# A change to a kernel

A Trainium2 kernel in raw Bass. Each change is traced through the code before it is run; then its result is given, and at the end why.

## The inputs

From the reference program:

~~~python
D_MODEL = 1024
BATCH = 1
SEQ = 512
DEPTH = 2
D_CONV = D_MODEL
CONV_WIDTH = 3
RET_HEADS = 4
RET_QK_DIM = 128
RET_V_DIM = 256
RET_QK = RET_HEADS * RET_QK_DIM
RET_V = RET_HEADS * RET_V_DIM
CHUNK = 128
ROPE_BASE = 10000.0
D_FF = 4 * D_MODEL
EPS = 1e-6
MAX_START = 1024
IN_SIZES = (D_CONV, D_CONV, D_CONV, RET_QK, RET_QK, RET_V, RET_V, D_MODEL, D_MODEL)
D_IN = 3 * D_CONV + 2 * RET_QK + 2 * RET_V + 2 * D_MODEL
DEPTH_2 = 1
GRID_W = 64
CTX_LEN = 256
N_MIXERS = 2
N_MOD = 6
NORM_EPS = 1e-6
NA_HEADS = 16
NA_HEAD_DIM = D_MODEL // NA_HEADS
NA_WIN_H = 8
NA_WIN_W = 16
HY_FILTER_WIDTH = 64
HY_EMB_DIM = 33
HY_BANDS = (HY_EMB_DIM - 1) // 2
HY_SHORT_WIDTH = 3
HY_DECAY_TARGET = 1e-2
HY_SHORT_DECAY_PCT = 0.3
HY_LONG_DECAY_PCT = 1.5
D_FF_2 = 2816
FFN_CONV_WIDTH = 3
_drawn_inputs = setup_inputs
def setup_inputs(seed=0):
    out = dict(first_inputs(seed))
    for name, value in second_inputs(seed + 1).items():
        if name != "x":
            out[name + "_2"] = value
    return out
def setup_inputs(seed=0):
    import zlib
    import numpy as np
    out = dict(_drawn_inputs(seed))
    spreads = {}
    factors = {'ret_norm': 6.576,
     'norm_final': 2.727,
     'l0_norm1_2': 7.842,
     'l0_na_q_gain_2': 8.0,
     'l0_na_k_gain_2': 8.0,
     'l0_na_rpb_2': 8.0,
     'l0_ffn_conv_b_2': 31.567,
     'l0_norm2_2': 8.0}
    for name, (base, spread) in spreads.items():
        noise = np.random.default_rng([zlib.crc32(name.encode()), seed]).standard_normal(out[name].shape)
        drawn = base * np.exp(spread * noise) if base else spread * noise
        out[name] = __import__('jax').numpy.asarray(drawn.astype(out[name].dtype))
    for name, factor in factors.items():
        out[name] = (out[name] * factor).astype(out[name].dtype)
    return out
~~~

## The kernel

This version passes the check below. Parts that the changes do not touch are left out, as marked.

~~~python
from contextlib import ExitStack
import numpy as np
import concourse.bass as bass
from concourse import mybir
F32 = mybir.dt.float32
F32R = mybir.dt.float32r
I32 = mybir.dt.int32
ACT = mybir.ActivationFunctionType
ALU = mybir.AluOpType
AX_X = mybir.AxisListType.X
P = 128
D = 1024
DT = D // P
S = 512
DEPTH = 2
EPS = 1e-6
RING = 4
BLK = DT * P
LOW_COLS = 2 * P
RH, RQK, RV = 4, 128, 256
TOK = S // P
ROPE_BASE = 10000.0
FF = 4 * D
FF_GROUPS = FF // D
V_WIDE = 512
V_TILES = D // V_WIDE
QK_JOBS = 2 * RH
V_JOBS = RH * RV // P
G_JOBS = RH * RV // P
PAIR_JOBS = 2 * DT
CONV_JOBS = 3 * DT
O_JOBS = DT
# ... lines 33 to 41 stand in the diff
LAYER_JOBS = JOB_FF + FF_GROUPS * FF_GROUP_JOBS
TILE_H = 0
TILE_V = TILE_H + DT
TILE_QK = TILE_V + V_JOBS
TILE_OG = TILE_QK + QK_JOBS
TILE_BZ = TILE_OG + DT
TILE_MIX = TILE_BZ + DT
TILE_H2 = TILE_MIX + DT
TILE_FF = TILE_H2 + DT
LAYER_TILES = TILE_FF + FF_GROUPS * DT
EV_G = 0
EV_RET = EV_G + G_JOBS
EV_MIX = EV_RET + DT
EV_LAYER = EV_MIX + DT
MOD_TILES = 6 * DT
MOD_LAYER = MOD_TILES // DEPTH
MOD_GROUP = MOD_LAYER // FF_GROUPS
MOD_CTX = 2 * DT * MOD_GROUP // MOD_TILES
MOD_REST = MOD_GROUP - MOD_CTX
# ... lines 61 to 63 left out
CTX = 256
# ... lines 65 to 104 left out
PAR_NORM1 = 0
PAR_NORM2 = PAR_NORM1 + DT
PAR_RET = PAR_NORM2 + DT
PAR_CONV = PAR_RET + DT
# ... lines 109 to 116 left out
PAR_BMOD = PAR_CB2 + FF2_T
PAR_BCTX = PAR_BMOD + 2 * MOD_TILES
PAR_FREQ = PAR_BCTX + 4 * DT
PAR_COND = PAR_FREQ + 1
PARAMS = -(-(PAR_COND + 2 * DT) // 8) * 8
HALF_PI = float(np.pi / 2)
PI_LOW = 3.1415925
INV_2PI = float(1.0 / (2.0 * np.pi))
TWO_PI_1 = 6.28125
TWO_PI_2 = 1.9350051879882812e-03
TWO_PI_3 = float(2 * np.pi - 6.28125 - 1.9350051879882812e-03)
ROUND_MAGIC = 12582912.0
def build(nc, x, ctx_in, weights, mod_weights, params, positions, decay, key_mask, rpb, block_ones, ident, out):
# ... lines 130 to 133 left out
    with ctx:
        sem = lambda name: ctx.enter_context(nc.semaphore(name))
        KB = 1024
        base = -(-nc.sbuf_base // 64) * 64
        def at(name, offset, shape, dt=F32):
            return nc.alloc_sbuf_tensor_at(name, [P, *shape], dt, offset=base + offset)
# ... lines 140 to 142 left out
        X = at("X", 0, [DT, S])
        H_hi, H_lo, Hf, Hlf = pair("H", 16 * KB)
        A_hi, A_lo, Af, Alf = pair("A", 48 * KB)
        B_hi, B_lo, Bf, Blf = pair("B", 80 * KB)
        C_hi, C_lo, Cf, Clf = pair("C", 112 * KB)
# ... lines 148 to 150 left out
        decay_sb = at("decay_sb", 192 * KB, [RH, S])
        rope = at("rope", 200 * KB, [2, S])
        par = at("par", 204 * KB, [PARAMS])
        ones = at("ones", 204 * KB + 4 * PARAMS, [P])
        mod = at("mod", 204 * KB + 4 * PARAMS + 512, [2 * MOD_TILES])
        cond = at("cond", 204 * KB + 4 * PARAMS + 512 + 8 * MOD_TILES, [DT, 2])
        eps = at("eps", 204 * KB + 4 * PARAMS + 512 + 8 * MOD_TILES + 64, [1])
        small = at("small", 204 * KB + 4 * PARAMS + 512 + 8 * MOD_TILES + 96, [8])
        mod_ctx = at("mod_ctx", 204 * KB + 4 * PARAMS + 512 + 8 * MOD_TILES + 320, [4 * DT])
# ... lines 160 to 165 stand in the diff
        SQUARES = (2, 0)
        ctx_acc = at("ctx_acc", 106 * KB, [MOD_CTX, P])
        mod_w = at("mod_w", 80 * KB, [MOD_GROUP, BLK])
        ST = at("ST", 112 * KB, [3, 2, S], F32R)
        st_tmp = at("st_tmp", 124 * KB, [2, S])
        V_hi = at("V_hi", 80 * KB, [TOK, RH * RV], F32R)
        V_lo = at("V_lo", 96 * KB, [TOK, RH * RV], F32R)
        z_pos = at("z_pos", 124 * KB, [S], I32)
# ... lines 174 to 202 left out
        gains = at("gains", 204 * KB + 4 * PARAMS + 512 + 8 * MOD_TILES + 128, [3 * DT + 8])
        stat = at("stat", 204 * KB + 4 * PARAMS + 512 + 8 * MOD_TILES + 256, [12])
        MIN, SUM, INV, IDLE = 0, 2, 4, 6
        CTX_BANK, SUM_BANK, SCORE_BANKS, TURN_BANK, OUT_BANK = 2, 3, (4, 5), 6, 7
# ... lines 207 to 213 stand in the diff
        jobs_done = sem("jobs_done")
        bank_free = sem("bank_free")
        tiles_ready = sem("tiles_ready")
        ev_ready = sem("ev_ready")
        ss_ready = sem("ss_ready")
        ms_ready = sem("ms_ready")
        rt_ready = sem("rt_ready")
# ... lines 221 to 224 left out
        pv_done = sem("pv_done")
        o_copied = sem("o_copied")
        var_ready = sem("var_ready")
        dev_ready = sem("dev_ready")
# ... lines 229 to 235 stand in the diff
        xn_squared = sem("xn_squared")
        par_loaded = sem("par_loaded")
        decay_loaded = sem("decay_loaded")
        angles_ready = sem("angles_ready")
# ... lines 240 to 275 left out
        def vector(which, m=0, who=0):
# ... lines 277 to 280 left out
        def all_of(which, who=0):
# ... lines 282 to 298 left out
        def _(sp):
# ... lines 300 to 329 left out
            for m in range(DT):
                sp.wait_ge(bank_free, ROUNDS * RING - DT + RING + m + 1)
# ... lines 332 to 374 left out
        def _(pe):
            def product(dst, w, xs, start, stop):
                for a, (l, r) in enumerate(((0, 0), (0, 1), (1, 0))):
                    mm = nc.tensor.matmul(dst, w[l], xs[r], start=start and a == 0, stop=stop and a == 2)
                return mm
            def job(n, q, hi, lo, tiles, kt=DT):
                pe.wait_ge(w_lo_ready, n + 1)
                pe.wait_ge(bank_free, n + 1)
                for k in range(kt):
                    if tiles is not None:
                        pe.wait_ge(tiles_ready, tiles + (k + 1))
# ... lines 386 to 396 stand in the diff
                if by_token:
                    for t in range(TOK):
                        nc.tensor.matmul(ps[:, TOKEN_BANK, 2 * t:2 * t + 2], E[:, SUMSQ, t * P:(t + 1) * P],
                                         ones[:, 0:2], start=True, stop=True)
                nc.tensor.matmul(ps[:, NORM_BANK, :], ones[:, :], E[:, SUMSQ, :], start=True,
                                 stop=True).then_inc(ms_ready, 1)
            def value_jobs(L, n0, tiles):
# ... lines 404 to 410 stand in the diff
                        pe.wait_ge(w_lo_ready, n0 + i * RING + (q + 1))
                        for kk in range(V_TILES):
                            k = q * V_TILES + kk
                            pe.wait_ge(tiles_ready, tiles + (k + 1))
                            for t in range(TOK):
                                mm = product(ps[:, i * TOK + t, :],
                                             (H_hi[:, k, t * P:(t + 1) * P], H_lo[:, k, t * P:(t + 1) * P]),
# ... lines 418 to 427 stand in the diff
                    product(ps[:, RET_BANKS[u % 3], 0:S - j * P], (A_hi[:, RH + h, k_tile], A_lo[:, RH + h, k_tile]),
                            (A_hi[:, h, j * P:S], A_lo[:, h, j * P:S]), True, True).then_inc(sc_ready, 1)
                def values(u):
                    h, j = divmod(u, TOK)
                    pe.wait_ge(st_ready, L * 16 + (u + 1))
                    if j == 0 and h >= 2:
                        pe.wait_ge(o_copied, L * RH + (h - 1))
                    n = S - j * P
                    for t in range(2):
                        v = slice((2 * h + t) * P, (2 * h + t + 1) * P)
                        mm = product(ps[:, O_BANKS[h % 2] + t, j * P:S], (V_hi[:, j, v], V_lo[:, j, v]),
                                     (ST[:, u % 3, 0, 0:n], ST[:, u % 3, 1, 0:n]), j == 0, j == TOK - 1)
                    mm.then_inc(pv_done, 1)
                def variance(h):
                    pe.wait_ge(o_copied, L * RH + (h + 1))
                    if h:
                        pe.wait_ge(dev_ready, L * RH + h)
                    nc.tensor.matmul(ps[:, VAR_BANK, :], ones[:, :], Alf[:, h, :], start=True, stop=False)
# ... lines 446 to 460 stand in the diff
            for L in range(DEPTH):
                n = L * LAYER_JOBS
# ... lines 463 to 477 stand in the diff
                            job(n + JOB_MIX + i * RING + q, q, H_hi, H_lo, tiles + TILE_H)
                        else:
                            job(n + JOB_MIX + i * RING + q, q, B_hi, B_lo, tiles + TILE_BZ)
                jobs(n + JOB_O, O_JOBS, A_hi, A_lo, tiles + TILE_MIX)
                for g in range(FF_GROUPS):
                    hi, lo = ((A_hi, A_lo), (C_hi, C_lo))[g % 2]
                    ng = n + JOB_FF + g * FF_GROUP_JOBS
                    if g == 0:
                        job(ng, 0, H_hi, H_lo, tiles + TILE_H2)
# ... lines 487 to 511 left out
            def dense(T, kind, first, last):
# ... lines 513 to 521 left out
                for k in range(first, last):
                    if T == 0 and kind == "k":
                        pe.wait_ge(tiles_ready, ATT_TILE + (k + 1))
# ... lines 525 to 543 left out
            def head_sums(T, kind):
                pe.wait_ge(sq_ready[kind], T + 1)
                if kind == "kc":
                    dst, src = ps[:, CTX_BANK, CTX:2 * CTX], sq_kc
                    pe.wait_ge(vt_ready, 2 * T)
                elif kind == "k":
                    dst, src = ps[:, SUM_BANK, :], sq_k
                    pe.wait_ge(v_ready, 2 * T)
                else:
                    dst, src = ps[:, SUM_BANK, :], sq_q
                    pe.wait_ge(root_ready["k"], T + 1)
                nc.tensor.matmul(dst, block_sb[:, :], src[:, :], start=True, stop=True).then_inc(sum_ready[kind], 1)
# ... lines 556 to 716 left out
            for g, kt in enumerate(FF2_GROUPS):
                hi, lo = ((A_hi, A_lo), (B_hi, B_lo))[g % 2]
# ... lines 719 to 723 left out
        def _(act):
            act.dma_start(par[:, :], params).then_inc(par_loaded, 16)
            act.dma_start(z_pos[:, :], positions).then_inc(par_loaded, 16)
            def ahead(r, q):
                s = (q + RING - 1) % RING
                m = r if q == 0 else r + 1
                if isinstance(m, int) and m >= ROUNDS:
                    return
                act.wait_ge(w_loaded[s], (m + 1) * 16)
                act.wait_ge(jobs_done, m * RING + (s + 1))
                nc.scalar.activation(w_hi[:, s, :], w_raw[:, s, :], ACT.Copy).then_inc(w_hi_ready, 1)
            def ahead_at(n):
                ahead(n // RING if n % RING == RING - 1 else n // RING - 1, (n + 1) % RING)
            def phase(r0, rounds, epilogue=None, per_body=1):
                with act.Fori(0, rounds // per_body) as i:
                    for s in range(per_body * RING):
                        r, q = r0 + i * per_body + s // RING, s % RING
                        ahead(r, q)
                        if epilogue is not None:
                            epilogue(r, i, s)
            def evacuate(r, q, func, dst):
                act.wait_ge(jobs_done, r * RING + (q + 1 + RING))
                nc.scalar.activation(dst, ps[:, q, :], func).then_inc(ev_ready, 1)
            def gate(r, s, src, dst):
                act.wait_ge(bank_free, r * RING + (s + 1 + RING))
                nc.scalar.activation(dst, src, ACT.Sigmoid).then_inc(ev_ready, 1)
            def gates(dst):
                def epilogue(r, i, s):
                    if s % 2 == 0:
                        gate(r, s, dst[:, s, :], dst[:, s, :])
                return epilogue
            def root(v, dst, by_token=False):
# ... lines 756 to 759 left out
                nc.scalar.activation(dst, ps[:, NORM_BANK, :], ACT.Sqrt, bias=eps[:, :],
                                     scale=1.0 / D).then_inc(rt_ready, 1)
            def stream_high(m, base, L):
                nc.scalar.activation(H_hi[:, m, :], X[:, m, :], ACT.Copy,
                                     scale=par[:, base + L * PAR_LAYER + m:base + L * PAR_LAYER + m + 1]).then_inc(h_high, 1)
            def stream_parts(n, m, base, L, last=False):
                act.wait_ge(bank_free, n + m + RING + 1)
# ... lines 767 to 777 left out
            def high_parts(v, shift):
                for m in range(DT):
                    act.wait_ge(h_scaled, v * DT + (m + 1))
                    nc.scalar.activation(H_hi[:, m, :], Hlf[:, m, :], ACT.Identity,
                                         bias=vector(shift, m)).then_inc(h_high, 1)
            act.wait_ge(par_loaded, 32)
            for j in range(X_PARTS):
                part = slice(j * X_PART, (j + 1) * X_PART)
                act.wait_ge(x_loaded[j], 16)
                for m in range(j * X_PART, (j + 1) * X_PART):
                    stream_high(m, PAR_NORM1, 0)
                if j < RING - 1:
                    first_high(j)
                nc.scalar.activation(Af[:, part, :], X[:, part, :], ACT.Square).then_inc(x_squared, 1)
            nc.scalar.activation(cond[:, :, :], par[:, PAR_COND:PAR_COND + 2 * DT], ACT.Sigmoid).then_inc(cond_sig, 1)
            act.dma_start(decay_sb[:, :, :], decay).then_inc(decay_loaded, 16)
            for L in range(DEPTH):
                r = L * (LAYER_JOBS // RING)
                norm_round(r + JOB_V // RING, 2 * L, True)
                if L == 0:
                    act.wait_ge(angles_ready, 1)
# ... lines 799 to 804 stand in the diff
                        nc.scalar.activation(Clf[:, 2 * h + t, :], ps[:, O_BANKS[h % 2] + t, :], ACT.Copy)
                        sq = nc.scalar.activation(Alf[:, h + RH * t, :], ps[:, O_BANKS[h % 2] + t, :], ACT.Square)
                    sq.then_inc(o_copied, 1)
# ... lines 808 to 817 stand in the diff
                    stream_parts(L * LAYER_JOBS + JOB_O, m, PAR_NORM2, L)
                for g in range(FF_GROUPS):
                    rg = r + (JOB_FF + g * FF_GROUP_JOBS) // RING
                    act.wait_ge(mod_used, L * FF_GROUPS + g + 1)
                    act.dma_start(mod_w[:, :, :], mod_weights[L * FF_GROUPS + g]).then_inc(mod_loaded, 16)
                    if g == 0:
                        norm_round(rg, 2 * L + 1)
                        phase(rg + 1, DT // RING - 1)
                    else:
                        phase(rg, DT // RING)
# ... lines 828 to 848 left out
            nc.scalar.activation(ctx_root[:, :], ps[:, MOD_BANK, 0:CTX], ACT.Sqrt, bias=eps[:, :],
                                 scale=1.0 / D).then_inc(ctx_rt_ready, 1)
# ... lines 851 to 862 left out
            def squares(T, kind):
                src, raw = projected(T, kind)
# ... lines 865 to 870 left out
                nc.scalar.activation(raw, src, ACT.Copy).then_inc(raw_copied[kind], 1)
# ... lines 872 to 947 left out
            for g, kt in enumerate(FF2_GROUPS):
                def gate(r, i, s):
                    if s % 2:
                        return
                    t = s // 2
                    act.wait_ge(jobs_done, r * RING + (s + 1 + RING))
                    nc.scalar.activation(gated[:, t, 1:S + 1], ps[:, s, :], ACT.Copy).then_inc(ev_ready, 1)
                    m = i * 2 + (m0 + t)
                    act.wait_ge(conv_ready, m + 1)
                    nc.scalar.activation(conv[:, t, :], conv[:, t, :], ACT.Gelu,
                                         bias=par[:, bass.ds(m + PAR_CB2, 1)]).then_inc(ev_ready, 1)
# ... lines 959 to 967 left out
        def _(dve):
            fence = dve.drain
            V = nc.vector
            def split(whole, hi, lo, ready=tiles_ready):
# ... lines 972 to 974 left out
                V.tensor_tensor(lo, whole, hi.bitcast(F32), ALU.subtract).then_inc(ready, 1)
            def column(base, L, m=0):
                return par[:, bass.ds(L * PAR_LAYER + m + base, 1)]
            def job_done(r, q):
                dve.wait_ge(jobs_done, r * RING + (q + 1 + RING))
# ... lines 980 to 986 left out
            def stream_low(v, m, gain):
                dve.wait_ge(h_high, v * DT + (m + 1))
                V.scalar_tensor_tensor(out=H_lo[:, m, :], in0=X[:, m, :], scalar=gain(m), in1=H_hi[:, m, :].bitcast(F32),
                                       op0=ALU.mult, op1=ALU.subtract).then_inc(tiles_ready, 1)
# ... lines 991 to 994 left out
            def add_to_stream(r, i, q):
                job_done(r, q)
                m = i * RING + q
                V.tensor_tensor(X[:, m, :], X[:, m, :], ps[:, q, :], ALU.add).then_inc(bank_free, 1)
            def finish_stream(v, m, gain, last=False):
                fence()
                if not last:
                    stream_low(v, m, gain)
                return stream_square(v, m)
            def invert_root(v, by_token=False):
                dve.wait_ge(rt_ready, v + 1)
                if by_token:
                    V.reciprocal(token_rstd[:, :], token_rstd[:, :])
# ... lines 1008 to 1014 stand in the diff
                fence()
# ... lines 1016 to 1054 stand in the diff
            pair_sum(0, 0, 4)
            fence()
            V.tensor_tensor(E[:, SUMSQ, :], Af[:, 0, :], Af[:, 1, :], ALU.add).then_inc(ss_ready, 1)
# ... lines 1058 to 1064 stand in the diff
                invert_root(2 * L, True)
                for i in range(V_JOBS // RING):
                    job_done(r + (JOB_V // RING + i), RING - 1)
                    for t in range(TOK):
                        bank = ps[:, i * TOK + t, :].rearrange("p (h v) -> p h v", v=RV)
                        V.tensor_reduce(small[:, 0:2], bank, AX_X, ALU.add)
# ... lines 1071 to 1073 left out
                        for h in range(2):
                            last = V.tensor_scalar(Cf[:, 0, h * RV:(h + 1) * RV], bank[:, h, :], small[:, 2 + h:3 + h],
                                                   token_rstd[:, 2 * t:2 * t + 1], ALU.add, ALU.mult)
                        if i == 0:
                            last.then_inc(bank_free, 2)
                        cols = slice(i * 512, (i + 1) * 512)
                        split(Cf[:, 0, :], V_hi[:, t, cols], V_lo[:, t, cols])
                    if i == 0:
                        dve.wait_ge(sines_ready, 2)
                        for a in range(2):
# ... lines 1084 to 1090 stand in the diff
                        V.tensor_tensor(Cf[:, 0, :], ps[:, q, :], turns[:, 0, :], ALU.mult)
                        V.tensor_tensor(Cf[half:P, 1, :], ps[0:half, q, :], turns[0:half, 1, :], ALU.mult)
# ... lines 1093 to 1101 stand in the diff
                    dve.wait_ge(sc_ready, L * (RH * TOK) + (u + 1))
                    if u >= 3:
# ... lines 1104 to 1112 stand in the diff
                        if m % 2 == 0:
# ... lines 1114 to 1135 stand in the diff
                        s = 3 * t
# ... lines 1137 to 1164 stand in the diff
                        gate_in(r + JOB_MIX // RING + i, q, Cf[:, q, :])
                        dve.wait_ge(ev_ready, L * EV_LAYER + i * 2 + (EV_MIX + q // 2 + 1))
                        job_done(r + JOB_MIX // RING + i, q + 1)
                        V.tensor_tensor(Cf[:, 4, :], Cf[:, q, :], ps[:, q + 1, :], ALU.mult).then_inc(bank_free, 1)
                        fence()
                        V.tensor_tensor(Alf[:, m, :], Cf[:, 4, :], Alf[:, m, :], ALU.add)
                        split(Alf[:, m, :], A_hi[:, m, :], A_lo[:, m, :])
                gain = lambda m: column(PAR_NORM2 + m, L)
# ... lines 1173 to 1178 left out
                def ff_up(rg, hi, lo, lo_f):
                    with dve.Fori(0, DT // RING) as i:
                        for q in range(RING):
                            m = i * RING + q
                            job_done(rg + i, q)
                            V.tensor_tensor(E[:, q % 2, :], ps[:, q, :], rstd[:, :], ALU.mult).then_inc(bank_free, 1)
# ... lines 1185 to 1214 left out
                for g in range(FF_GROUPS):
                    rg = r + (JOB_FF + g * FF_GROUP_JOBS) // RING
                    ff_up(rg, *((A_hi, A_lo, Alf) if g % 2 == 0 else (C_hi, C_lo, Clf)))
                    ff_down(rg + DT // RING, g)
                dve.wait_ge(mod_used, L * FF_GROUPS + (FF_GROUPS + 1))
                lanes = L * (2 * MOD_LAYER)
                V.tensor_tensor(mod[:, bass.ds(lanes, 2 * MOD_LAYER)], ps[:, MOD_BANK, 0:2 * MOD_LAYER],
# ... lines 1222 to 1228 stand in the diff
                return ap.rearrange("p (c r) -> p c r", r=GRID_H)
            for a, (which, who, gain) in enumerate(((SC1, 0, PAR_N1), (SC1, 1, PAR_N1), (SC2, 0, PAR_N2))):
                fence()
                tiles = MOD_CTX if which < 2 else MOD_REST
                V.scalar_tensor_tensor(out=gains[:, a * DT:(a + 1) * DT].rearrange("p (g s) -> p g s", s=tiles),
                                       in0=all_of(which, who), scalar=1.0,
                                       in1=par[:, gain:gain + DT].rearrange("p (g s) -> p g s", s=tiles),
                                       op0=ALU.add, op1=ALU.mult)
            V.tensor_scalar(gains[:, 3 * DT:3 * DT + 1], par[:, PAR_QG:PAR_QG + 1], -HD ** -0.5, None, ALU.mult)
            dve.wait_ge(rt_ready, 2 * DEPTH + 1)
# ... lines 1239 to 1250 left out
            V.tensor_reduce(ctx_sum[:, :], ctx_sq[:, :, :].rearrange("p k t -> p t k"), AX_X,
                            ALU.add).then_inc(ctx_ss_ready, 1)
            def adaptive(v, gain0, shift, columns_order):
                dve.wait_ge(rt_ready, v + 1)
                V.reciprocal(E[:, ROOT, :], E[:, ROOT, :])
                fence()
                def scaled(m):
                    src, rstd, dst = X[:, m, :], E[:, ROOT, :], Hlf[:, m, :]
                    if columns_order:
                        src, rstd, dst = by_column(src), by_column(rstd), in_columns(dst)
                    V.scalar_tensor_tensor(out=dst, in0=src, scalar=gains[:, gain0 + m:gain0 + m + 1], in1=rstd,
                                           op0=ALU.mult, op1=ALU.mult).then_inc(h_scaled, 1)
                def low(m):
                    dve.wait_ge(h_high, (v - 1) * DT + (m + 1))
                    V.scalar_tensor_tensor(out=H_lo[:, m, :], in0=Hlf[:, m, :], scalar=vector(shift, m),
                                           in1=H_hi[:, m, :].bitcast(F32), op0=ALU.add,
                                           op1=ALU.subtract).then_inc(tiles_ready, 1)
# ... lines 1268 to 1276 left out
            for m in range(DT + 1):
# ... lines 1278 to 1281 left out
                if m:
                    dve.wait_ge(hc_high, m)
                    V.scalar_tensor_tensor(out=HC_lo[:, m - 1, :], in0=HC_lo_f[:, m - 1, :],
                                           scalar=vector(SH1, m - 1, 1), in1=HC_hi[:, m - 1, :].bitcast(F32),
                                           op0=ALU.add, op1=ALU.subtract).then_inc(hc_ready, 1)
# ... lines 1287 to 1306 left out
            def item_split(T, kind):
                whole, hi, lo = item_parts(T, kind)
# ... lines 1309 to 1330 left out
            def values_turned(T, part):
                first, count = 4 * part, 4 - part
                dve.wait_ge(v_mm, 2 * T + part + 1)
                V.tensor_copy(v_sb[:, T % 2, first:first + count, :].rearrange("p a v -> p (a v)"),
                              ps[:, SUM_BANK, 0:count * P]).then_inc(v_ready, 1)
# ... lines 1336 to 1377 left out
            dve.sem_inc(bank_free, ATT_JOBS)
            for i in range(DT // RING):
                for q in range(RING):
                    m = i * RING + q
                    job_done(WO_ROUND + i, q)
                    V.scalar_tensor_tensor(out=by_column(X[:, m, :]), in0=in_columns(ps[:, q, :]), scalar=vector(G1, m),
                                           in1=by_column(X[:, m, :]), op0=ALU.mult, op1=ALU.add).then_inc(bank_free, 1)
# ... lines 1385 to 1390 left out
            for g, kt in enumerate(FF2_GROUPS):
                hi, lo, lo_f = ((A_hi, A_lo, Alf), (B_hi, B_lo, Blf))[g % 2]
                with dve.Fori(0, 2 * kt // RING) as i:
                    for t in range(2):
# ... lines 1395 to 1397 left out
                        dve.wait_ge(ev_ready, m * 2 + (ATT_EV + 1))
# ... lines 1399 to 1403 left out
                        V.scalar_tensor_tensor(out=conv[:, t, :], in0=gated[:, t, 2:S + 2], scalar=col(2),
                                               in1=conv[:, t, :], op0=ALU.mult, op1=ALU.add).then_inc(conv_ready, 1)
                        dve.wait_ge(ev_ready, m * 2 + (ATT_EV + 2))
                        job_done(r + i, 2 * t + 1)
                        k = i * 2 + t
                        V.tensor_tensor(lo_f[:, k, :], conv[:, t, :], ps[:, 2 * t + 1, :], ALU.mult).then_inc(bank_free, 2)
# ... lines 1410 to 1412 left out
                for i in range(DT // RING):
                    for q in range(RING):
                        m = i * RING + q
                        job_done(r + i, q)
                        add = V.scalar_tensor_tensor(out=X[:, m, :], in0=ps[:, q, :], scalar=vector(G2, m),
                                                     in1=X[:, m, :], op0=ALU.mult, op1=ALU.add)
                        add.then_inc(bank_free, 1)
                r += DT // RING
def tiles_of(w):
    k, m = w.shape
    return w.reshape(k // P, P, m // P, P).transpose(2, 1, 0, 3).reshape(m // P, P, k)
def columns(v):
    return np.ascontiguousarray(v.reshape(-1, P).T)
def hybrid_stream(w_in, w_conv_out, w_ret_out, w_o, w_up, w_down):
# ... lines 1427 to 1439 stand in the diff
    return np.concatenate(blocks)
def decay_table():
    log_gamma = np.log1p(-np.exp2(-5.0 - np.arange(RH)))
    rel = np.arange(S)[None, :] - np.arange(P)[:, None]
    t = np.where(rel >= 0, np.exp(log_gamma[:, None, None] * np.maximum(rel, 0)), 0.0) * RQK ** -0.5
    return np.ascontiguousarray(t.transpose(1, 0, 2).astype(np.float32))
def stream_of_features(x):
    return np.ascontiguousarray(x.T.reshape(-1, P, x.shape[0]).transpose(1, 0, 2))
def attention_stream(w_qkv, w_o, w_up, w_down):
    q, k, v = (tiles_of(w_qkv[:, i * D:(i + 1) * D]) for i in range(3))
    up = tiles_of(w_up)
    a, g = up[:FF2_T], up[FF2_T:]
    blocks = []
# ... lines 1453 to 1455 left out
    for kt in FF2_GROUPS:
# ... lines 1457 to 1491 left out
def kernel(**inputs):
# ... lines 1493 to 1495 left out
    blocks = [hybrid_stream(*(a[n][l] for n in ("w_in", "w_conv_out", "w_ret_out", "w_o", "w_up", "w_down")))
# ... lines 1497 to 1520 left out
~~~

## The check

Each version is built for the chip and then run in the instruction-level simulator with its race detector on. The run must end, and the outputs must be finite and agree with the reference within bounds. A version can fail by a data race, a semaphore race, a deadlock, NaN or inf, wrong values, a read of memory that it has not written, or a refusal by the build. The simulator fills memory that was never written with NaN and refuses most reads of bytes that still belong to an earlier tile.

## Change 1, to the kernel above

~~~diff
--- before.py
+++ after.py
@@ -33,9 +33,10 @@
 JOB_V = 0
 JOB_QK = JOB_V + V_JOBS
 JOB_G = JOB_QK + QK_JOBS
-JOB_RET = JOB_G + G_JOBS
-JOB_CONV = JOB_RET + PAIR_JOBS
-JOB_MIX = JOB_CONV + CONV_JOBS
+JOB_CONV = JOB_G + G_JOBS
+JOB_RET = JOB_CONV + CONV_JOBS
+JOB_MIX = JOB_RET + PAIR_JOBS
+EARLY_G = 2
 JOB_O = JOB_MIX + PAIR_JOBS
 JOB_FF = JOB_O + O_JOBS
 FF_GROUP_JOBS = 2 * DT
@@ -160,6 +161,7 @@
         rstd = at("rstd", 207 * KB, [S])
         rstd_sq = at("rstd_sq", 209 * KB, [S])
         token_rstd = at("token_rstd", 211 * KB, [2 * TOK])
+        early = at("early", 212 * KB, [2 * EARLY_G, S])
         turns = at("turns", 128 * KB, [2, S])
         E = at("E", 104 * KB, [4, S])
         ROOT, SUMSQ = 2, 3
@@ -207,7 +209,7 @@
         ps = ctx.enter_context(nc.psum_tensor("ps", [P, 8, 512], F32))
         NORM_BANK, MOD_BANK, TOKEN_BANK = 4, 5, 6
         RET_BANKS, VAR_BANK = (4, 5, 1), 0
-        O_BANKS = (6, 2)
+        O_BANKS = (2, 6)
         w_loaded = [sem(f"w_loaded{q}") for q in range(RING)]
         w_hi_ready = sem("w_hi_ready")
         w_lo_ready = sem("w_lo_ready")
@@ -229,7 +231,7 @@
         x_loaded = [sem(f"x_loaded{j}") for j in range(X_PARTS)]
         x_squared = sem("x_squared")
         sq_done = sem("sq_done")
-        rstd_ready = sem("rstd_ready")
+        mod_read = sem("mod_read")
         ctx_loaded = sem("ctx_loaded")
         ctx_squared = sem("ctx_squared")
         xn_ready = sem("xn_ready")
@@ -386,11 +388,9 @@
                     mm = product(ps[:, q, :], (w_hi[:, q, k * P:(k + 1) * P], w_lo[:, q, k * P:(k + 1) * P]),
                                  (hi[:, k, :], lo[:, k, :]), k == 0, k == kt - 1)
                 mm.then_inc(jobs_done, 1)
-            def jobs(n0, count, hi, lo, tiles, kt=DT, before=None):
+            def jobs(n0, count, hi, lo, tiles, kt=DT):
                 with pe.Fori(0, count // RING) as i:
                     for q in range(RING):
-                        if before is not None and q == 0:
-                            pe.wait_ge(*before)
                         job(n0 + i * RING + q, q, hi, lo, tiles, kt)
             def norm_sum(v, by_token=False):
                 pe.wait_ge(ss_ready, v + 1)
@@ -404,7 +404,9 @@
                 pe.wait_ge(bank_free, n0 + RING)
                 for i in range(V_JOBS // RING):
                     if i == 1:
-                        pe.wait_ge(rstd_ready, L + 1)
+                        pe.wait_ge(rt_ready, 2 * L + 1)
+                        if L:
+                            pe.wait_ge(mod_read, L)
                     for q in range(RING):
                         if i == 0 and q == 2:
                             norm_sum(2 * L, True)
@@ -418,10 +420,15 @@
                                              [w[:, q, kk * V_WIDE:(kk + 1) * V_WIDE] for w in (w_hi, w_lo)],
                                              k == 0, k == DT - 1)
                         mm.then_inc(jobs_done, 1)
-            def attention(L):
-                pe.wait_ge(tiles_ready, L * LAYER_TILES + TILE_OG)
+            def attention(L, n):
+                def g_job(m):
+                    job(n + JOB_G + m, m % RING, H_hi, H_lo, L * LAYER_TILES + TILE_H)
                 def scores(u):
                     h, j = divmod(u, TOK)
+                    if j == 0:
+                        pe.wait_ge(tiles_ready, L * LAYER_TILES + TILE_QK + 2 * (h + 1))
+                    if u == 2:
+                        pe.wait_ge(bank_free, n + JOB_G + EARLY_G + RING)
                     if u >= 3:
                         pe.wait_ge(st_ready, L * 16 + (u - 2))
                     k_tile = slice(j * P, (j + 1) * P)
@@ -446,15 +453,23 @@
                     nc.tensor.matmul(ps[:, VAR_BANK, :], ones[:, :], Alf[:, RH + h, :], start=False,
                                      stop=True).then_inc(var_ready, 1)
                 units = RH * TOK
+                g_job(0)
                 scores(0)
                 scores(1)
+                g_job(1)
                 for u in range(units):
                     if u + 2 < units:
                         scores(u + 2)
                     values(u)
                     if u % TOK == 1 and u > TOK:
                         variance(u // TOK - 1)
+                pe.wait_ge(o_copied, L * RH + (RH - 1))
+                g_job(2)
                 variance(RH - 1)
+                g_job(3)
+                pe.wait_ge(dev_ready, L * RH + RH)
+                for m in range(4, G_JOBS):
+                    g_job(m)
             pe.sem_inc(jobs_done, RING)
             pe.sem_inc(bank_free, RING)
             pe.sem_inc(mod_used, 1)
@@ -463,15 +478,14 @@
                 tiles = L * LAYER_TILES
                 value_jobs(L, n + JOB_V, tiles + TILE_H)
                 jobs(n + JOB_QK, QK_JOBS, H_hi, H_lo, tiles + TILE_H)
-                attention(L)
-                jobs(n + JOB_G, G_JOBS, H_hi, H_lo, tiles + TILE_H, before=(dev_ready, L * RH + RH))
+                attention(L, n)
+                jobs(n + JOB_CONV, CONV_JOBS, H_hi, H_lo, tiles + TILE_H)
                 with pe.Fori(0, PAIR_JOBS // RING) as i:
                     for q in range(RING):
                         if q % 2 == 0:
                             job(n + JOB_RET + i * RING + q, q, H_hi, H_lo, tiles + TILE_H)
                         else:
                             job(n + JOB_RET + i * RING + q, q, C_hi, C_lo, tiles + TILE_OG)
-                jobs(n + JOB_CONV, CONV_JOBS, H_hi, H_lo, tiles + TILE_H)
                 with pe.Fori(0, PAIR_JOBS // RING) as i:
                     for q in range(RING):
                         if q % 2 == 0:
@@ -799,6 +813,9 @@
                     nc.scalar.activation(rope[:, 0, :], Cf[:, 4, :], ACT.Sin).then_inc(sines_ready, 1)
                     nc.scalar.activation(rope[:, 1, :], Cf[:, 5, :], ACT.Sin).then_inc(sines_ready, 1)
                 phase(r + JOB_V // RING + 1, (V_JOBS + QK_JOBS) // RING - 1)
+                for m in range(EARLY_G):
+                    ahead(r + JOB_G // RING, m)
+                    gate(r + JOB_G // RING, m, early[:, m, :], early[:, EARLY_G + m, :])
                 for h in range(RH):
                     act.wait_ge(pv_done, L * (RH * TOK) + TOK * (h + 1))
                     for t in range(2):
@@ -808,10 +825,11 @@
                     act.wait_ge(var_ready, L * RH + (h + 1))
                     nc.scalar.activation(Af[:, h, :], ps[:, VAR_BANK, :], ACT.Sqrt, bias=eps[:, :],
                                          scale=1.0 / RV).then_inc(dev_ready, 1)
-                phase(r + JOB_G // RING, G_JOBS // RING,
-                      lambda r, i, s: gate(r, s, Bf[:, s, :], Bf[:, 4 + s % 2, :]))
-                phase(r + JOB_RET // RING, PAIR_JOBS // RING, gates(Bf))
+                for m in range(EARLY_G, G_JOBS):
+                    ahead(r + (JOB_G + m) // RING, m % RING)
+                    gate(r + (JOB_G + m) // RING, m % RING, Bf[:, m % RING, :], Bf[:, 4 + m % 2, :])
                 phase(r + JOB_CONV // RING, CONV_JOBS // RING)
+                phase(r + JOB_RET // RING, PAIR_JOBS // RING, gates(Af))
                 phase(r + JOB_MIX // RING, PAIR_JOBS // RING, gates(Cf))
                 for m in range(O_JOBS):
                     ahead(r + (JOB_O + m) // RING, m % RING)
@@ -1008,7 +1026,7 @@
                 V.reciprocal(rstd[:, :], rstd[:, :])
                 fence()
                 if by_token:
-                    V.tensor_tensor(rstd_sq[:, :], rstd[:, :], rstd[:, :], ALU.mult).then_inc(rstd_ready, 1)
+                    V.tensor_tensor(rstd_sq[:, :], rstd[:, :], rstd[:, :], ALU.mult)
             V.memset(ones[:, :], 1.0)
             V.memset(eps[:, :], EPS)
             def add_square(m):
@@ -1016,39 +1034,50 @@
                 if m == 0:
                     return V.tensor_copy(E[:, SUMSQ, :], Hf[:, 0, :])
                 return V.tensor_tensor(E[:, SUMSQ, :], E[:, SUMSQ, :], Hf[:, m, :], ALU.add)
+            def rope_angles(which):
+                if which == 0:
+                    V.tensor_copy(Cf[:, 0, :], z_pos[:, :])
+                    fence()
+                    V.tensor_scalar(Cf[:, 0, :], Cf[:, 0, :], par[:, PAR_FREQ:PAR_FREQ + 1], None, ALU.mult)
+                shift = (0.25, 0.0)[which]
+                fence()
+                V.tensor_scalar(Cf[:, 1, :], Cf[:, 0, :], INV_2PI, shift, ALU.mult, ALU.add)
+                fence()
+                V.tensor_scalar(Cf[:, 1, :], Cf[:, 1, :], ROUND_MAGIC, None, ALU.add)
+                fence()
+                V.tensor_scalar(Cf[:, 1, :], Cf[:, 1, :], -ROUND_MAGIC, None, ALU.add)
+                fence()
+                V.scalar_tensor_tensor(out=Cf[:, 2, :], in0=Cf[:, 1, :], scalar=-TWO_PI_1, in1=Cf[:, 0, :],
+                                       op0=ALU.mult, op1=ALU.add)
+                fence()
+                V.scalar_tensor_tensor(out=Cf[:, 3, :], in0=Cf[:, 1, :], scalar=-TWO_PI_2, in1=Cf[:, 2, :],
+                                       op0=ALU.mult, op1=ALU.add)
+                fence()
+                V.scalar_tensor_tensor(out=Cf[:, 2, :], in0=Cf[:, 1, :], scalar=-TWO_PI_3, in1=Cf[:, 3, :],
+                                       op0=ALU.mult, op1=ALU.add)
+                fence()
+                if which == 0:
+                    V.tensor_scalar(Cf[:, 2, :], Cf[:, 2, :], HALF_PI, None, ALU.add)
+                    fence()
+                V.tensor_scalar(Cf[:, 4 + which, :], Cf[:, 2, :], PI_LOW, -PI_LOW, ALU.min, ALU.max)
+                if which == 1:
+                    fence()
+                    V.tensor_scalar(Cf[P // 2:P, 5, :], Cf[P // 2:P, 5, :], -1.0, None, ALU.mult).then_inc(angles_ready, 1)
+            pair_sum = lambda dst, a, b: V.tensor_tensor(Af[:, dst:dst + 2, :], Af[:, a:a + 2, :], Af[:, b:b + 2, :], ALU.add)
+            first_gain = lambda m: column(PAR_NORM1 + m, 0)
             dve.wait_ge(par_loaded, 32)
-            for m in range(DT):
-                stream_low(0, m, lambda m: column(PAR_NORM1 + m, 0))
-            def rope_angles():
-                V.tensor_copy(Cf[:, 0, :], z_pos[:, :])
-                fence()
-                V.tensor_scalar(Cf[:, 0, :], Cf[:, 0, :], par[:, PAR_FREQ:PAR_FREQ + 1], None, ALU.mult)
-                for which, shift in ((0, 0.25), (1, 0.0)):
-                    fence()
-                    V.tensor_scalar(Cf[:, 1, :], Cf[:, 0, :], INV_2PI, shift, ALU.mult, ALU.add)
-                    fence()
-                    V.tensor_scalar(Cf[:, 1, :], Cf[:, 1, :], ROUND_MAGIC, None, ALU.add)
-                    fence()
-                    V.tensor_scalar(Cf[:, 1, :], Cf[:, 1, :], -ROUND_MAGIC, None, ALU.add)
-                    fence()
-                    V.scalar_tensor_tensor(out=Cf[:, 2, :], in0=Cf[:, 1, :], scalar=-TWO_PI_1, in1=Cf[:, 0, :],
-                                           op0=ALU.mult, op1=ALU.add)
-                    fence()
-                    V.scalar_tensor_tensor(out=Cf[:, 3, :], in0=Cf[:, 1, :], scalar=-TWO_PI_2, in1=Cf[:, 2, :],
-                                           op0=ALU.mult, op1=ALU.add)
-                    fence()
-                    V.scalar_tensor_tensor(out=Cf[:, 2, :], in0=Cf[:, 1, :], scalar=-TWO_PI_3, in1=Cf[:, 3, :],
-                                           op0=ALU.mult, op1=ALU.add)
-                    fence()
-                    if which == 0:
-                        V.tensor_scalar(Cf[:, 2, :], Cf[:, 2, :], HALF_PI, None, ALU.add)
-                        fence()
-                    V.tensor_scalar(Cf[:, 4 + which, :], Cf[:, 2, :], PI_LOW, -PI_LOW, ALU.min, ALU.max)
-                fence()
-                V.tensor_scalar(Cf[P // 2:P, 5, :], Cf[P // 2:P, 5, :], -1.0, None, ALU.mult).then_inc(angles_ready, 1)
-            pair_sum = lambda dst, a, b: V.tensor_tensor(Af[:, dst:dst + 2, :], Af[:, a:a + 2, :], Af[:, b:b + 2, :], ALU.add)
+            stream_low(0, 0, first_gain)
+            stream_low(0, 1, first_gain)
+            rope_angles(0)
+            stream_low(0, 2, first_gain)
+            stream_low(0, 3, first_gain)
+            rope_angles(1)
+            stream_low(0, 4, first_gain)
+            stream_low(0, 5, first_gain)
             dve.wait_ge(x_squared, 2)
             pair_sum(0, 0, 2)
+            stream_low(0, 6, first_gain)
+            stream_low(0, 7, first_gain)
             dve.wait_ge(x_squared, X_PARTS)
             pair_sum(4, 4, 6)
             fence()
@@ -1058,7 +1087,6 @@
             for L in range(DEPTH):
                 r = L * (LAYER_JOBS // RING)
                 if L == 0:
-                    rope_angles()
                     dve.wait_ge(cond_sig, 1)
                     V.tensor_tensor(cond[:, :, :].rearrange("p k c -> p (k c)"), cond[:, :, :].rearrange("p k c -> p (k c)"),
                                     par[:, PAR_COND:PAR_COND + 2 * DT], ALU.mult)
@@ -1084,7 +1112,10 @@
                             V.tensor_tensor(turns[:, a, :], rope[:, a, :], rstd[:, :], ALU.mult)
                 fence()
                 dve.wait_ge(decay_loaded, 16)
-                with dve.Fori(0, QK_JOBS // RING) as i:
+                def gate_in(r, q, dst):
+                    job_done(r, q)
+                    V.tensor_tensor(dst, ps[:, q, :], rstd[:, :], ALU.mult).then_inc(bank_free, 1)
+                for i in range(QK_JOBS // RING):
                     for q in range(RING):
                         job_done(r + JOB_QK // RING + i, q)
                         half = P // 2
@@ -1093,9 +1124,11 @@
                         V.tensor_tensor(Cf[0:half, 1, :], ps[half:P, q, :], turns[half:P, 1, :],
                                         ALU.mult).then_inc(bank_free, 1)
                         fence()
-                        m = i * RING + q
+                        m = (q % 2) * RH + (i * RING + q) // 2
                         V.tensor_tensor(Alf[:, m, :], Cf[:, 0, :], Cf[:, 1, :], ALU.add)
                         split(Alf[:, m, :], A_hi[:, m, :], A_lo[:, m, :])
+                for m in range(EARLY_G):
+                    gate_in(r + JOB_G // RING, m, early[:, m, :])
                 for u in range(RH * TOK):
                     h, j = divmod(u, TOK)
                     n = S - j * P
@@ -1104,9 +1137,6 @@
                         dve.wait_ge(pv_done, L * (RH * TOK) + (u - 2))
                     V.tensor_tensor(st_tmp[:, u % 2, 0:n], ps[:, RET_BANKS[u % 3], 0:n], decay_sb[:, h, 0:n], ALU.mult)
                     split(st_tmp[:, u % 2, 0:n], ST[:, u % 3, 0, 0:n], ST[:, u % 3, 1, 0:n], st_ready)
-                def gate_in(r, q, dst):
-                    job_done(r, q)
-                    V.tensor_tensor(dst, ps[:, q, :], rstd[:, :], ALU.mult).then_inc(bank_free, 1)
                 for i in range(G_JOBS // RING):
                     for q in range(RING):
                         m = i * RING + q
@@ -1114,22 +1144,21 @@
                             dve.wait_ge(dev_ready, L * RH + (m // 2 + 1))
                             V.reciprocal(Af[:, m // 2, :], Af[:, m // 2, :])
                             fence()
-                        gate_in(r + JOB_G // RING + i, q, Bf[:, q, :])
+                        raw, gate = Bf[:, q, :], Bf[:, 4 + q % 2, :]
+                        if m < EARLY_G:
+                            raw, gate = early[:, m, :], early[:, EARLY_G + m, :]
+                        else:
+                            gate_in(r + JOB_G // RING + i, q, raw)
                         V.scalar_tensor_tensor(out=Bf[:, 6, :], in0=Clf[:, m, :], scalar=column(PAR_RET + m, L),
                                                in1=Af[:, m // 2, :], op0=ALU.mult, op1=ALU.mult)
                         fence()
-                        V.tensor_tensor(Bf[:, 6, :], Bf[:, q, :], Bf[:, 6, :], ALU.mult)
+                        V.tensor_tensor(Bf[:, 6, :], raw, Bf[:, 6, :], ALU.mult)
                         fence()
                         dve.wait_ge(ev_ready, L * EV_LAYER + (EV_G + m + 1))
-                        V.tensor_tensor(Clf[:, m, :], Bf[:, 4 + q % 2, :], Bf[:, 6, :], ALU.mult)
+                        V.tensor_tensor(Clf[:, m, :], gate, Bf[:, 6, :], ALU.mult)
+                        if m == 0:
+                            dve.wait_ge(pv_done, (L + 1) * (RH * TOK))
                         split(Clf[:, m, :], C_hi[:, m, :], C_lo[:, m, :])
-                with dve.Fori(0, PAIR_JOBS // RING) as i:
-                    for q in range(0, RING, 2):
-                        gate_in(r + JOB_RET // RING + i, q, Bf[:, q, :])
-                        dve.wait_ge(ev_ready, L * EV_LAYER + i * 2 + (EV_RET + q // 2 + 1))
-                        job_done(r + JOB_RET // RING + i, q + 1)
-                        V.tensor_tensor(Alf[:, i * 2 + q // 2, :], Bf[:, q, :], ps[:, q + 1, :],
-                                        ALU.mult).then_inc(bank_free, 1)
                 V.memset(z[:, :, 0:2], 0.0)
                 with dve.Fori(0, DT // RING) as i:
                     for t in range(RING):
@@ -1137,28 +1166,35 @@
                         rs = lambda s: r + JOB_CONV // RING + i * 3 + s // RING
                         m = i * RING + t
                         job_done(rs(s), s % RING)
-                        V.tensor_tensor(Cf[:, 0, :], ps[:, s % RING, :], rstd_sq[:, :], ALU.mult).then_inc(bank_free, 1)
+                        V.tensor_tensor(Af[:, 3, :], ps[:, s % RING, :], rstd_sq[:, :], ALU.mult).then_inc(bank_free, 1)
                         fence()
                         job_done(rs(s + 1), (s + 1) % RING)
-                        V.tensor_tensor(z[:, t % 2, 2:S + 2], Cf[:, 0, :], ps[:, (s + 1) % RING, :],
+                        V.tensor_tensor(z[:, t % 2, 2:S + 2], Af[:, 3, :], ps[:, (s + 1) % RING, :],
                                         ALU.mult).then_inc(bank_free, 1)
                         fence()
-                        V.tensor_scalar(Cf[:, 4, :], z[:, t % 2, 2:S + 2], column(PAR_CONV + 2 * DT, L, m), None, ALU.mult)
+                        V.tensor_scalar(Af[:, 4, :], z[:, t % 2, 2:S + 2], column(PAR_CONV + 2 * DT, L, m), None, ALU.mult)
                         fence()
-                        V.scalar_tensor_tensor(out=Cf[:, 5, :], in0=z[:, t % 2, 1:S + 1],
-                                               scalar=column(PAR_CONV + DT, L, m), in1=Cf[:, 4, :],
+                        V.scalar_tensor_tensor(out=Af[:, 5, :], in0=z[:, t % 2, 1:S + 1],
+                                               scalar=column(PAR_CONV + DT, L, m), in1=Af[:, 4, :],
                                                op0=ALU.mult, op1=ALU.add)
                         fence()
-                        V.scalar_tensor_tensor(out=Cf[:, 4, :], in0=z[:, t % 2, 0:S],
-                                               scalar=column(PAR_CONV, L, m), in1=Cf[:, 5, :],
+                        V.scalar_tensor_tensor(out=Af[:, 4, :], in0=z[:, t % 2, 0:S],
+                                               scalar=column(PAR_CONV, L, m), in1=Af[:, 5, :],
                                                op0=ALU.mult, op1=ALU.add)
                         fence()
-                        V.tensor_tensor(Cf[:, 4, :], Cf[:, 4, :], rstd[:, :], ALU.mult)
+                        V.tensor_tensor(Af[:, 4, :], Af[:, 4, :], rstd[:, :], ALU.mult)
                         fence()
                         job_done(rs(s + 2), (s + 2) % RING)
-                        V.tensor_tensor(Blf[:, m, :], Cf[:, 4, :], ps[:, (s + 2) % RING, :],
+                        V.tensor_tensor(Blf[:, m, :], Af[:, 4, :], ps[:, (s + 2) % RING, :],
                                         ALU.mult).then_inc(bank_free, 1)
                         split(Blf[:, m, :], B_hi[:, m, :], B_lo[:, m, :])
+                with dve.Fori(0, PAIR_JOBS // RING) as i:
+                    for q in range(0, RING, 2):
+                        gate_in(r + JOB_RET // RING + i, q, Af[:, q, :])
+                        dve.wait_ge(ev_ready, L * EV_LAYER + i * 2 + (EV_RET + q // 2 + 1))
+                        job_done(r + JOB_RET // RING + i, q + 1)
+                        V.tensor_tensor(Alf[:, i * 2 + q // 2, :], Af[:, q, :], ps[:, q + 1, :],
+                                        ALU.mult).then_inc(bank_free, 1)
                 with dve.Fori(0, PAIR_JOBS // RING) as i:
                     for q in range(0, RING, 2):
                         m = i * 2 + q // 2
@@ -1222,7 +1258,7 @@
                                 par[:, bass.ds(lanes + PAR_BMOD, 2 * MOD_LAYER)], ALU.add)
                 lanes = L * (2 * DT)
                 V.tensor_tensor(mod_ctx[:, bass.ds(lanes, 2 * DT)], ps[:, MOD_BANK, 2 * MOD_LAYER:2 * MOD_LAYER + 2 * DT],
-                                par[:, bass.ds(lanes + PAR_BCTX, 2 * DT)], ALU.add)
+                                par[:, bass.ds(lanes + PAR_BCTX, 2 * DT)], ALU.add).then_inc(mod_read, 1)
             def by_column(ap):
                 return ap.rearrange("p (r c) -> p c r", c=GRID_W)
             def in_columns(ap):
@@ -1427,13 +1463,13 @@
     t = tiles_of(w_in)
     conv_b, conv_c, conv_u = t[0:DT], t[DT:2 * DT], t[2 * DT:3 * DT]
     at = 3 * DT
-    qk = t[at:at + QK_JOBS]
+    qk = t[at:at + QK_JOBS].reshape(2, RH, P, D).transpose(1, 0, 2, 3).reshape(QK_JOBS, P, D)
     v = w_in[:, (at + QK_JOBS) * P:(at + QK_JOBS + V_JOBS) * P]
     v = v.reshape(-1, V_TILES, P, V_JOBS * P // V_WIDE, V_WIDE).transpose(3, 0, 2, 1, 4).reshape(-1, P, D)
     g = t[at + QK_JOBS + V_JOBS:at + QK_JOBS + V_JOBS + G_JOBS]
     gate_a, gate_b = t[-2 * DT:-DT], t[-DT:]
     both = lambda *parts: np.stack(parts, 1).reshape(-1, P, D)
-    blocks = [v, qk, g, both(gate_b, tiles_of(w_ret_out)), both(conv_c, conv_u, conv_b),
+    blocks = [v, qk, g, both(conv_c, conv_u, conv_b), both(gate_b, tiles_of(w_ret_out)),
               both(gate_a, tiles_of(w_conv_out)), tiles_of(w_o)]
     for i in range(FF_GROUPS):
         blocks += [tiles_of(w_up[:, i * D:(i + 1) * D]), tiles_of(w_down[i * D:(i + 1) * D])]
~~~

### Trace

1. Hunks in order.
- Job constants: CONV now precedes RET; JOB_G=16, JOB_CONV=24, JOB_RET=48, JOB_MIX=64; EARLY_G=2.
- `early` at 212 KB, 4 rows of 2 KiB.
- O_BANKS become (2, 6).
- `rstd_ready` is dropped and `mod_read` added.
- `jobs` loses `before`.
- value_jobs waits on rt_ready and mod_read.
- attention now runs the G jobs itself, with per-head tile waits.
- PE runs CONV before RET.
- ACT: early gates, G gates unrolled, RET gates in Af.
- DVE: angles interleaved with stream_low; QK unrolled with permuted m; early gate_in; G loop with a late pv_done wait; conv scratch in Af[3..5]; RET after conv, in Af.
- mod_read increment; host qk and block order.

2. Space. The top named in print was `token_rstd`, 211 KB + 32 bytes; `early` ends at 220 KB, plus `base`. The value of `nc.sbuf_base` and the left-out allocations (lines 174 to 202) do not show, so the total cannot be formed. Against the 224 KiB active partition, 4 KiB remains for base. This stays a residual risk of refusal or overlap.

3. Do host order and tile order agree? `reshape(2, RH, P, D).transpose(1, 0, 2, 3)` gives q0,k0,q1,k1,... DVE stores job 0 at m=0, job 1 at m=4, job 2 at m=1, job 7 at m=7. scores reads `A_hi[:, RH + h]` and `A_hi[:, h]` after TILE_QK + 2(h+1), exactly those two tiles. The blocks list is v, qk, g, conv, ret, matching the constants. Closed.

4. Value banks 4 to 7 at i==1. Previously a DVE signal guarded them. Readers now: ACT reads NORM_BANK 4, and the by_token lines (left out) precede the Sqrt that increments rt_ready; ScalarE is strict FIFO per the Trainium skill's PSUM page, and DVE already takes token_rstd after that same count. DVE's reader of bank 5 is the mod/mod_ctx pair, whose second instruction increments mod_read; at L=1 PE waits for 1. Head outputs in banks 6 and 7 were covered by o_copied in layer 0. Closed.

5. Early G on PE, L=0 (n=0). bank_free is preloaded with 4 and stands at 20 after V and QK. g_job(0) is job 16, bank 0, needing 17: QK job 12 has been evacuated. scores(0) and scores(1) write banks 4 and 5; the V reads there precede the tiles_ready count they wait for. g_job(1), bank 1, needs 18. scores(2) uses bank 1 and waits 0+16+2+4=22, which only both early gate_in calls supply. VAR_BANK 0 first comes at u=5, after that wait. Closed.

6. Can this cycle? ACT's earlier phase ends with ahead(3,3), so weight slots 0, 1, 2 of round 4 are already converted. Early m=0 converts slot 3 needing jobs_done 20 (job 15 plus preload); m=1 converts slot 0 of round 5 needing 21 (job 16). Both come from PE without ACT's later work. DVE gate_in needs G0 and G1, which PE issues before scores(2). gate(1) needs bank_free 22. Then ACT's head loop waits for pv_done, which needs st_ready from DVE, which waits only for scores and earlier values. Later, G5's slot is converted at ACT m=2, G6's at m=3 and G7's at m=4; gate 2 waits DVE gate_in 2, needing G2, issued before variance(3). The low-part conversion is not printed, but it serves the same slot counts. No cycle is found.

7. Banks at the tail. g_job(2) and g_job(3) write 2 and 3. With O_BANKS (2,6), heads 0 and 2 used 2 and 3; `pe.wait_ge(o_copied, L * RH + (RH - 1))` means heads 0..2 are copied. Head 3 is in 6,7. Bank_free needs of 19 and 20 are met by 22. variance(3) writes bank 0, then dev_ready 4 precedes G4 in bank 0. G5 in bank 1 follows values(14), which waited on the st_ready that closes DVE's read of scores(14). First values(0) writes bank 2 after st_ready 1, later on DVE than QK job 14's evacuation. Closed.

8. Does DVE overwrite V while PE reads it? At m=0 DVE has waited only dev_ready 1 before writing `Bf[:, 6, :]`, bytes 92 to 94 KB. V_hi token tile 3 is 92 to 96 KB; those bytes are its columns 0 to 511, heads 0 and 1. Their last reader is values(7). DVE at u=15 already waited `pv_done` 13, so values(12) is done. The first `Bf[:, q, :]` write is at m=2, after `dve.wait_ge(pv_done, (L + 1) * (RH * TOK))`. C_hi[0] overlies ST and its split follows that wait as well. Early raw and gate live outside B. Closed.

9. Head buffers. ACT writes Clf[0..1] over `turns` after pv_done 4; values need st_ready, and DVE forms the first ST after all QK reads of turns. Af[h] takes Sqrt after var_ready, on PE later than all scores of head h. Alf squares overwrite low parts of q_h and k_h as `h` and `RH + h` after pv_done 4(h+1), past that head's scores; other heads' tiles are untouched. Closed.

10. ACT gates for m=2..7 write Bf[4+m%2]. Gate 4 needs bank_free from gate_in 4, issued after DVE read gate 2. Bf[2] is rewritten at m=6 after ev_ready for m=2. `early` in layer 1 is rewritten after DVE's layer 0 ev_ready waits and reads; ACT's write follows DVE's new bank_free. Closed.

11. Conv before RET. C_hi/C_lo must survive for RET; the printed conv scratch is Af[3..5], outputs B. `z` is allocated in left-out lines. If it lay in C the RET operand would be spoilt; the choice of Af[3..5] is consistent with z in Af[0..2], but the place does not show. DVE's last Af reads are earlier on its queue. V is dead, so B writes are safe. RET then uses Af[0] and Af[2]: gate_in, bank_free, ACT in-place sigmoid, ev_ready, read. Alf is free after the variances. MIX writes Cf only after its job 0 is done, hence after PE's RET reads of C.

12. Counts: DVE increments tiles_ready for OG then BZ, same totals; ev_ready runs G 8, RET 8, MIX 8; CONV adds none. conv rounds begin at r+6, RET at r+12, both whole.

13. Startup. rope_angles(0) leaves Cf[0] and Cf[4]; rope_angles(1) rewrites Cf[1..3] and Cf[5] with fences, and z_pos at Cf[6] is untouched. The V phase writes only Cf[0], while ACT's Sin reads Cf[4], Cf[5]. stream_low waits on h_high from ACT, which needs no DVE result there. pair_sum(0,0,2), (4,4,6), fence, (0,0,4) keeps the full sum.

14. Weighing. No printed line yields a failure. The riskiest new access is the Bf[6] write during attention, closed by pv_done 13 together with the head columns. Unseen risks are the room for `early` and the place of `z`. The forecast is a pass.

Verdict before the run: it passes the check (chance of passing: 81 in 100).

### Result

The version passed the check. It also gave the right result on a Trainium2 chip.

## Why change 1 passed

A near version failed with a data race:

~~~text
RaceCondition: Single-core race (core 0)
WRITE(C_hi_62) without proper synchronization with prior op READ(ST_86) which is PE instruction #587, but this WRITE is only synchronized with PE instructions through #567.
Prior Instruction I-1270 :  PE Matmult out=[dt.float32@ps_set+3968:[[4096, 128], [1, 128]]] in=[dt.float32r@ST_86_set:[[3072, 128], [1, 128]], dt.float32r@V_lo_89_set+3968:[[4096, 128], [1, 128]]] start_tensor_calc=False stop_tensor_calc=True tile_size=(128, 128) tile_position=(0, 0)  update:S[pv_done]++1
Current Instruction I-12213 : DVE TensorCopy out=[dt.float32r@C_hi_62_set:[[4096, 128], [1, 512]]] in=[dt.float32@C_lo_f_65_set:[[4096, 128], [1, 512]]] 
~~~

From that version to this one:

~~~diff
--- before.py
+++ after.py
@@ -1157,4 +1157,6 @@
                         dve.wait_ge(ev_ready, L * EV_LAYER + (EV_G + m + 1))
                         V.tensor_tensor(Clf[:, m, :], gate, Bf[:, 6, :], ALU.mult)
+                        if m == 0:
+                            dve.wait_ge(pv_done, (L + 1) * (RH * TOK))
                         split(Clf[:, m, :], C_hi[:, m, :], C_lo[:, m, :])
                 V.memset(z[:, :, 0:2], 0.0)
~~~

The easiest place to break is the first `split(Clf[:, m, :], C_hi[:, m, :], ...)`. `C_hi` and `ST` both start at 112 KB, so `C_hi` row 0 (2 KiB) covers the high part of `ST` slot 0. `values(15)` reads that slot, since 15 % 3 = 0. Before the change, `gate_in` at m=0 waited for a G job that PE ran after the whole of `attention`. The change moves that `gate_in` ahead of the score loop, so it no longer orders the split.

In the near version DVE had waited for `sc_ready` 16 and `pv_done` 13, neither of which covers `values(15)`. The message names that product. Its output at 3968 is bank 7, column 384. `V_lo` at 3968 is token tile 3, column 896, so h=3, t=1. The matmul updates `pv_done`. Between `scores(15)` and this read PE issues `values(13)`, `variance(2)`, `values(14)` and `values(15)`: 6+2+6+6 = 20 matmuls, matching #567 to #587.

`dve.wait_ge(pv_done, (L + 1) * (RH * TOK))` at m=0 waits for 16 per layer, which includes `values(15)`. DVE is strict FIFO, so m=1 follows. That this cross-engine overwrite lacks synchronization with the PE read comes from the message; the overlay comes from the code.

The trace in hindsight. Step 8 decided it: it set the `C_hi` split over `ST` and named the wait that the near version lacks, though in one sentence. Step 14 ranked the `Bf[6]` write first; the near run failed at the `C_hi` write.

False in step 8: "has waited only dev_ready 1". By m=0 DVE had also waited for `sc_ready` 16 and `pv_done` 13, the second of which the same step later uses.

Steps 2, 4, 6, 11 and 13 rested in part on left-out lines: the base, the by_token lines, low-part conversion, the place of `z`, and the V-phase and startup lines. The pass settles that `early` fits and that the order of conv and RET gives right values; it does not show where `z` lies.

To carry over. When a job's evacuation is moved earlier, list every later write that its wait also ordered, and check each overlaid buffer's last reader on the other engine against the waits that remain.
